# A change to a kernel

A Trainium2 kernel in Tile. Each change is traced through the code before it is run; then its result is given, and at the end why.

## The inputs

From the reference program:

~~~python
D_MODEL = 1024
BATCH = 1
SEQ = 512
DEPTH = 1
D_FOURIER = D_MODEL // 2
FOURIER_GROUPS = 4
D_SSM = D_MODEL // 2
SSM_GROUP = 16
SSM_GROUPS = D_SSM // SSM_GROUP
SSM_STATE = 64
N_DIRECTIONS = 2
DT_MIN = 1e-3
DT_MAX = 1e-1
N_BRANCHES = 2
D_IN = D_FOURIER + D_SSM + N_BRANCHES * D_MODEL
N_EXPERTS = 16
D_EXPERT = 2816
EC_CAPACITY = 2
PLE_DIM = 256
RMS_EPS = 1e-6
kernel_name = 'hybrid_fourier_s5_expert_choice_block'
_drawn_inputs = setup_inputs
def setup_inputs(seed: int = 0) -> dict:
    key = jax.random.key(seed)
    ks = jax.random.split(key, 24)
    def nrm(k, shape, scale):
        return jax.random.normal(k, shape, jnp.float32) * scale
    L = DEPTH
    G, N = SSM_GROUPS, SSM_STATE
    return {
        'x': nrm(ks[0], (BATCH, SEQ, D_MODEL), 1.0),
        'p': nrm(ks[1], (DEPTH, BATCH, SEQ, PLE_DIM), 1.0),
        'g_mix': 1.0 + nrm(ks[2], (L, D_MODEL), 0.01),
        'w_in': nrm(ks[3], (L, D_MODEL, D_IN), D_MODEL ** -0.5),
        'w_fourier': nrm(ks[4], (L, D_FOURIER, D_MODEL), D_FOURIER ** -0.5),
        'ssm_a_re': -0.5 + nrm(ks[5], (L, N_DIRECTIONS, G, N), 0.01),
        'ssm_a_im': math.pi * jnp.arange(N, dtype=jnp.float32) + nrm(ks[6], (L, N_DIRECTIONS, G, N), 0.01),
        'ssm_log_dt': jax.random.uniform(ks[7], (L, N_DIRECTIONS, G), jnp.float32,
                                         math.log(DT_MIN), math.log(DT_MAX)),
        'ssm_b_re': nrm(ks[8], (L, N_DIRECTIONS, G, N, SSM_GROUP), (2 * SSM_GROUP) ** -0.5),
        'ssm_b_im': nrm(ks[9], (L, N_DIRECTIONS, G, N, SSM_GROUP), (2 * SSM_GROUP) ** -0.5),
        'ssm_c_re': nrm(ks[10], (L, N_DIRECTIONS, G, SSM_GROUP, N), SSM_STATE ** -0.5),
        'ssm_c_im': nrm(ks[11], (L, N_DIRECTIONS, G, SSM_GROUP, N), SSM_STATE ** -0.5),
        'ssm_d': nrm(ks[12], (L, D_SSM), 1.0),
        'w_glu': nrm(ks[13], (L, D_SSM, 2 * D_MODEL), D_SSM ** -0.5),
        'w_out': nrm(ks[14], (L, D_MODEL, D_MODEL), D_MODEL ** -0.5),
        'g_ffn': 1.0 + nrm(ks[15], (L, D_MODEL), 0.01),
        'w_router': nrm(ks[16], (L, D_MODEL, N_EXPERTS), D_MODEL ** -0.5),
        'w_exp_gate': nrm(ks[17], (L, N_EXPERTS, D_MODEL, D_EXPERT), D_MODEL ** -0.5),
        'w_exp_up': nrm(ks[18], (L, N_EXPERTS, D_MODEL, D_EXPERT), D_MODEL ** -0.5),
        'w_exp_down': nrm(ks[19], (L, N_EXPERTS, D_EXPERT, D_MODEL), D_EXPERT ** -0.5),
        'g_ple': 1.0 + nrm(ks[20], (L, D_MODEL), 0.01),
        'w_ple_gate': nrm(ks[21], (L, D_MODEL, D_MODEL), D_MODEL ** -0.5),
        'w_ple_proj': nrm(ks[22], (L, PLE_DIM, D_MODEL), PLE_DIM ** -0.5),
        'g_final': 1.0 + nrm(ks[23], (D_MODEL,), 0.01),
    }
def setup_inputs(seed=0):
    import zlib
    import numpy as np
    out = dict(_drawn_inputs(seed))
    spreads = {}
    factors = {'g_mix': 7.202,
     'ssm_a_re': 27.376,
     'ssm_b_re': 3.505,
     'ssm_b_im': 3.344,
     'ssm_c_re': 3.53,
     'ssm_c_im': 3.298,
     'g_ffn': 6.582,
     'g_ple': 64.0,
     'g_final': 33.876,
     'w_ple_gate': 3.059}
    for name, (base, spread) in spreads.items():
        noise = np.random.default_rng([zlib.crc32(name.encode()), seed]).standard_normal(out[name].shape)
        drawn = base * np.exp(spread * noise) if base else spread * noise
        out[name] = __import__('jax').numpy.asarray(drawn.astype(out[name].dtype))
    for name, factor in factors.items():
        out[name] = (out[name] * factor).astype(out[name].dtype)
    return out
~~~

## The kernel

This version passes the check below. Parts that the changes do not touch are left out, as marked.

~~~python
import math
from contextlib import ExitStack, contextmanager
import numpy as np
import concourse.bass as bass
import concourse.tile as tile
from concourse import mybir
from concourse._compat import with_exitstack
F32 = mybir.dt.float32
F32R = mybir.dt.float32r
BF16 = mybir.dt.bfloat16
I32 = mybir.dt.int32
AF = mybir.ActivationFunctionType
OP = mybir.AluOpType
AX = mybir.AxisListType
PSUM = bass.MemoryType.PSUM
DRAM = bass.MemoryType.DRAM
SEQ = 512
D = 1024
DIN = 3072
# ... lines 20 to 25 stand in the diff
def token_of():
    part = np.arange(128)
    return (8 * (part % 64) + 4 * (part // 64))[:, None] + np.arange(4)[None, :]
def fourier_positions():
    c = np.arange(64)
    pos = [8 * c[:32], 8 * c[:32] + 4]
    for t in (1, 2, 3):
        pos.append(8 * c + t)
    pos.append(np.array([256]))
    return np.concatenate(pos)
def host_constants():
    tok = token_of()
    k = fourier_positions()
    ang = 2.0 * np.pi * ((tok[:, :, None] * k[None, None, :]) % SEQ) / SEQ
    seq = np.concatenate([np.cos(ang), np.sin(ang[:, :, 1:256])], axis=2)
    ch = np.arange(128)
    a2 = 2.0 * np.pi * ((ch[:, None] * ch[None, :]) % 128) / 128
    chan = np.concatenate([np.cos(a2), np.sin(a2)], axis=1) / 128.0
    cols = tok.T.reshape(-1)
    before = tok[:, :, None] > cols[None, None, :]
    slot = np.tile(np.arange(64), (128, 2))
    return {
        "seq_table": seq.astype(np.float32),
# ... lines 49 to 54 stand in the diff
def exp_sin_cos_coefficients():
    h = np.linspace(1e-3, np.pi / 2, 4001)
    xs = h * h
    s = np.polynomial.polynomial.polyfit(xs, (np.sin(h) / h - 1.0) / xs, 5, w=xs)
    c = np.polynomial.polynomial.polyfit(xs, (np.cos(h) - 1.0 + xs / 2) / (xs * xs), 4, w=xs * xs)
    return list(s), list(c)
SIN_C, COS_C = exp_sin_cos_coefficients()
MAGIC = 12582912.0
LOG2E = 1.4426950408889634
LN2_HI = 0.693359375
LN2_LO = -2.12194440054690583e-4
TWO_PI = 2.0 * math.pi
PI_1 = 6.28125
PI_2 = float(np.float32(1.9353071795864769e-3).view(np.int32) & ~0xFFF) and float(
    np.int32(np.float32(1.9353071795864769e-3).view(np.int32) & ~0xFFF).view(np.float32))
PI_3 = TWO_PI - PI_1 - PI_2
def dap(t, off, ap):
    return bass.AP(tensor=t.tensor, offset=t.offset + off, ap=[list(a) for a in ap])
def bview(a, dims):
    return bass.AP(tensor=a.tensor, offset=a.offset, ap=[list(a.ap[0])] + [list(d) for d in dims])
@with_exitstack
def block_kernel(ctx, tc, ins, cst, out, n_exp=NE, dbg=None, upto="end"):
    nc = tc.nc
    V, S, T, Q, GP = nc.vector, nc.scalar, nc.tensor, nc.sync, nc.gpsimd
    dbg = dbg or {}
    def dump(name, ap, idx=None):
        if name in dbg:
# ... lines 82 to 93 stand in the diff
                kw["bufs"] = bufs
# ... lines 95 to 100 stand in the diff
        old = tc.cur_priority
        tc.cur_priority = lanes.get(base, base)
        yield
        lanes[base] = tc.cur_priority
        tc.cur_priority = old
    URGENT, MAIN, BACK = 10000, 1000000, 2000000
    PREP = MAIN + 30
    tc.cur_priority = MAIN
# ... lines 109 to 115 stand in the diff
    GP.memset(mhalf, -0.5)
    warm = ctile([P, 1], "warm")
    S.activation(warm, mhalf, AF.Square)
    ident = ctile([P, P], "ident")
    def split(src, hi, lo):
        S.copy(hi, src)
        V.tensor_tensor(lo, src, hi.bitcast(F32), OP.subtract)
    def mm3(ps, lh, ll, rh, rl, first, last):
        T.matmul(ps, lh, rh, start=first, stop=False)
        T.matmul(ps, lh, rl, start=False, stop=False)
        T.matmul(ps, ll, rh, start=False, stop=last)
    wpool = Scope("wpool")
    def wchunk(parts, a, n):
        uid[0] += 1
        raw = wpool([P, 1024], f"raw{uid[0]}", bufs=3, tag="raw")
        hl = wpool([P, 2, 1024], f"hl{uid[0]}", F32R, bufs=2, tag="hl")
        rv = raw[:, :a * n].rearrange("p (a n) -> p a n", a=a)
        for c0, cols, ap in parts:
            Q.dma_start(rv[:, :, c0:c0 + cols] if cols != n else rv, ap)
        hi, lo = hl[:, 0, :a * n], hl[:, 1, :a * n]
        split(raw[:, :a * n], hi, lo)
        return (hi.rearrange("p (a n) -> p a n", a=a), lo.rearrange("p (a n) -> p a n", a=a))
    x = ins["x"]
    def load_x(dst, b, halves=(0, 1)):
        for h in halves:
            Q.dma_start(dst[64 * h:64 * h + 64, :], dap(x, (4 * h + b) * D, [[8 * D, 64], [1, D]]))
    def rms_small(pool, ss, name):
        v = pool(list(ss.shape), name + "v")
        V.tensor_scalar(v, ss, D * EPS, None, OP.add)
        r = pool(list(ss.shape), name + "r")
        GP.tensor_tensor(r, v, bview(mhalf[:], [[0, ss.shape[1]]]), OP.pow)
        return r
    gates = Scope("gates")
    fpool = Scope("fpool")
# ... lines 150 to 163 left out
    with lane(PREP):
# ... lines 165 to 199 left out
        def exp_exact(dst, src, name):
            xc, kf, r, pl = (s32(name + z, tag="e" + z) for z in "xkrp")
# ... lines 202 to 214 left out
        zr, zi, er = s32("zr"), s32("zi"), s32("er")
# ... lines 216 to 261 left out
        def cmul(orr, oi, ar, ai, br, bi, shape, neg_bi=False):
# ... lines 263 to 265 left out
            kw = dict(zip("abc", shape))
            kw.pop("abc"[len(shape) - 1])
            ta = ctmp([P, 512], f"ta{uid[0]}", tag="ta")[:, :n].rearrange(pat, **kw)
            tb = ctmp([P, 512], f"tb{uid[0]}", tag="tb")[:, :n].rearrange(pat, **kw)
# ... lines 270 to 272 left out
            ta = ctmp([P, 512], f"tc{uid[0]}", tag="ta")[:, :n].rearrange(pat, **kw)
            tb = ctmp([P, 512], f"td{uid[0]}", tag="tb")[:, :n].rearrange(pat, **kw)
# ... lines 275 to 282 left out
        PG, PH = sp([P, 2, 8, G], "PG"), sp([P, 2, 8, G], "PH")
# ... lines 284 to 306 left out
        junk = xs([P, D], f"junk{b}", tag="junk")
        ss = xs([P, 1], f"ss{b}")
        S.activation(junk, xt[b], AF.Square, accum_out=ss)
# ... lines 310 to 323 left out
        wh, wl = wchunk([(0, P, dap(w_in, c0, [[DIN, P], [P * DIN, 8], [1, P]]))], 8, P)
        ps = bank()
        for db in range(8):
# ... lines 327 to 329 left out
        ps = zblock(512 + j * P)
# ... lines 331 to 340 left out
        raw = wpool([P, 1024], f"seqraw{i}", tag="raw", bufs=3)
# ... lines 342 to 353 left out
    for k in range(8):
        g0 = 4 * k
        gT = gt([P, 2, 4, P], f"gT{k}", tag="gT")
# ... lines 357 to 361 left out
        with lane(URGENT):
# ... lines 363 to 380 left out
            src = ps[:].rearrange("p (r g c) -> p r g c", r=2, g=4)
# ... lines 382 to 389 left out
        for g0 in range(0, G, 4):
# ... lines 391 to 405 left out
    tg = gates([P, 16, 512], "tg")
    for j in range(16):
        ps = zblock(1024 + j * P)
# ... lines 409 to 411 left out
    pss = [bank() for _ in range(4)]
    for i in range(4):
        wh, wl = wchunk([(0, 512, dap(w_in, 2 * i * P * DIN, [[DIN, P], [P * DIN, 2], [1, 512]]))], 2, 512)
        for b in range(4):
            for j in range(2):
                db = 2 * i + j
                bs = slice(b * P, (b + 1) * P)
# ... lines 419 to 422 left out
    four = Scope("four")
    def four1(g):
        ps = bank()
# ... lines 426 to 433 left out
    for g in range(4):
# ... lines 435 to 437 left out
        pp, pq = bank(), bank()
# ... lines 439 to 443 left out
        ft = four([P, 512], f"ft{g}", tag="ft", bufs=1)
# ... lines 445 to 459 left out
    for i in range(4):
        wh, wl = wchunk([(0, 256, dap(w_f, 256 * i, [[D, P], [P * D, 4], [1, 256]]))], 4, 256)
# ... lines 462 to 470 left out
    with lane(URGENT):
# ... lines 472 to 481 left out
        eye = rt([P, 16], "eye")
# ... lines 483 to 485 left out
        for qb in range(4):
            ps = bank("s")
            for qi in range(2):
                c0 = qi * 240
# ... lines 490 to 513 left out
        ypool = Scope("ypool")
# ... lines 515 to 520 left out
        for r in range(2):
            S.copy(SP_[:64, r, :, 1:64], st[:64, 0:63, r].rearrange("p c g -> p g c"))
            V.tensor_copy(SP_[64:, r, :, 0:63], st[64:, 62::-1, r].rearrange("p c g -> p g c"))
        for pb in range(2):
            Y = yp2([P, 8, 8, 16], f"Y{pb}", tag="Y", bufs=2)
            for qh in range(2):
                ps = bank("s")
                for qi in range(4):
                    q = 8 * pb + 4 * qh + qi
                    cc = slice(qi * P, qi * P + P)
                    for n in range(3):
                        for hf in range(2):
# ... lines 533 to 535 left out
                            T.matmul(ps[64 * hf:64 * hf + 64, cc], lh, rh, start=n == 0, stop=n == 2)
                S.copy(Y[:, :, 4 * qh:4 * qh + 4].rearrange("p t q o -> p q t o"),
                       ps[:].rearrange("p (q t o) -> p q t o", q=4, t=8))
            for hh in range(2):
                ps = bank("s")
                for b in range(4):
                    T.transpose(ps[:, b * P:b * P + P], Y[:, 4 * hh + b].rearrange("p q o -> p (q o)"), ident)
                yg = yp2([P, 2, 4, 64], f"yg{pb}{hh}", tag="yg", bufs=2)
                S.activation(yg[:].rearrange("p h b c -> p b h c"), ps[:].rearrange("p (b h c) -> p b h c", b=4, h=2),
                             AF.Gelu_apprx_tanh)
                for hf in range(2):
                    k = 2 * hf + pb
                    sl = [t[:, k].rearrange("p (b h c) -> p b h c", b=4, h=2)[:, :, hh] for t in (yH, yL)]
                    if "yg" in dbg:
                        dump("yg", yg[:, hf], (k, slice(None), hh))
                    split(yg[:, hf], sl[0], sl[1])
    yp2.close()
    tmp_.close()
    cp.close()
# ... lines 555 to 582 stand in the diff
                        for w, nm in ((wg_, "g"), (wu_, "u")):
                            yield (e, nm, u, i), dap(w, e * D * FE + 2 * i * P * FE + f0,
                                                     [[FE, P], [P * FE, 2], [1, 2 * n2]]), 2 * n2
                else:
# ... lines 587 to 612 stand in the diff
                         for h in range(2)], 4, 256)
        pv, pg_ = bank(), bank()
        for h, ps in ((1, pg_), (0, pv)):
# ... lines 616 to 622 stand in the diff
        V.tensor_tensor(ta, ta, tg[:, j], OP.add)
# ... lines 624 to 828 stand in the diff
        "w_exp_down", "g_ple", "w_ple_gate", "w_ple_proj", "g_final"]
def kernel(**inputs):
    import concourse.bacc as _bacc
    from concourse.bass_utils import run_bass_kernel_spmd as _run
    nc = _bacc.Bacc("TRN2", target_bir_lowering=False, num_devices=1)
    arrays, ins, cst = {}, {}, {}
    for name in _INS:
        a = np.ascontiguousarray(inputs[name])
        arrays[f"in_{name}_dram"] = a
        ins[name] = nc.dram_tensor(f"in_{name}_dram", a.shape, mybir.dt.from_np(a.dtype), kind="ExternalInput").ap()
    for name, a in host_constants().items():
        arrays[f"const_{name}_dram"] = a
        cst[name] = nc.dram_tensor(f"const_{name}_dram", a.shape, mybir.dt.from_np(a.dtype),
                                   kind="ExternalInput").ap()
    out = nc.dram_tensor("out_0_dram", (1, SEQ, D), F32, kind="ExternalOutput").ap()
    with tile.TileContext(nc) as tc:
        block_kernel(tc, ins, cst, out)
    r = _run(nc, [arrays], core_ids=[0])
    return r.results[0]["out_0_dram"]
~~~

## The check

Each version is built for the chip and then run in the instruction-level simulator with its race detector on. The run must end, and the outputs must be finite and agree with the reference within bounds. A version can fail by a data race, a semaphore race, a deadlock, NaN or inf, wrong values, a read of memory that it has not written, or a refusal by the build. The simulator fills memory that was never written with NaN and refuses most reads of bytes that still belong to an earlier tile. Tile gives a tile its slot at its first write; tiles of one tag take their slots in the order in which the code first writes them, while other ready work may be reordered; a deadlock over slots is found when the kernel is built.

## Change 1, to the kernel above

~~~diff
--- before.py
+++ after.py
@@ -20,6 +20,8 @@
 G = 32
 NST = 64
 NE = 16
+REDO = 7
+SLACK = 1.2
 FE = 2816
 EPS = 1e-6
 P = 128
@@ -49,6 +51,10 @@
         "chan_table": chan.astype(np.float32),
         "before": before.astype(np.float32),
         "slot": slot.astype(np.float32),
+        "row2": (2 * tok[:, :, None]).astype(np.float32),
+        "half": (np.arange(128) // 64).astype(np.float32)[:, None],
+        "pair": np.tile(np.eye(64, dtype=np.float32), (2, 2)),
+        "four": np.tile(np.eye(32, 16, dtype=np.float32), (4, 1)),
         "ident": np.eye(128, dtype=np.float32),
         "eye16": np.tile(np.eye(16, dtype=np.float32), (8, 1)),
     }
@@ -82,12 +88,13 @@
             d = dbg[name]
             Q.dma_start(d if idx is None else d[idx], ap)
     const = ctx.enter_context(tc.tile_pool(name="const", bufs=1))
-    psum = ctx.enter_context(tc.tile_pool(name="psum", bufs=4, space=PSUM))
     dram = ctx.enter_context(tc.tile_pool(name="dram", bufs=1, space=DRAM))
     class Scope:
-        def __init__(self, name, side="left", bufs=1):
+        def __init__(self, name, side="left", bufs=1, **kw):
+            if not kw:
+                kw["side"] = side
             self.es = ExitStack()
-            self.p = self.es.enter_context(tc.tile_pool(name=name, bufs=bufs, side=side))
+            self.p = self.es.enter_context(tc.tile_pool(name=name, bufs=bufs, **kw))
         def __call__(self, shape, name, dt=F32, bufs=None, tag=None):
             kw = {}
             if bufs is not None:
@@ -95,6 +102,7 @@
             return self.p.tile(list(shape), dt, name=name, tag=tag or name, **kw)
         def close(self):
             self.es.close()
+    psum = Scope("psum", bufs=4, space=PSUM)
     lanes = {}
     @contextmanager
     def lane(base):
@@ -109,7 +117,7 @@
     uid = [0]
     def bank(tag="m"):
         uid[0] += 1
-        return psum.tile([P, 512], F32, name=f"ps{tag}{uid[0]}", tag="ps" + tag)
+        return psum([P, 512], f"ps{tag}{uid[0]}", tag="ps" + tag)
     def ctile(shape, name, dt=F32):
         return const.tile(list(shape), dt, name=name, tag=name)
     mhalf = ctile([P, 1], "mhalf")
@@ -555,28 +563,30 @@
     su.close()
     sp.close()
     if upto == "y":
-        for s in (ypool, gates, wpool):
+        for s in (ypool, gates, wpool, psum):
             s.close()
         return
     res = Scope("res", side="right")
     xr = res([P, 4, D], "xr")
-    RA, RB = 8, 6
-    ring_a = Scope("ring_a", side="right", bufs=RA)
-    ring_b = []
-    seq = [0]
-    def load_tile(ap, n):
-        i = seq[0]
-        seq[0] += 1
-        s = i % (RA + RB) if ring_b or i < RA else None
-        pool = ring_a if s < RA else ring_b[0]
-        t = pool([P, 2, D], f"w{i}", tag="w")
-        Q.dma_start(t[:, :, :n], ap)
-        return t
+    ring = Scope("ring", side="right")
+    free = [(ring, f"w{i}") for i in range(14)]
     UNITS = ((0, 512), (1024, 512), (2048, 384))
+    NB = max(n_exp - REDO, 1)
     wg_, wu_, wd_ = ins["w_exp_gate"], ins["w_exp_up"], ins["w_exp_down"]
+    def rows(w, k0):
+        return dap(w, k0 * P * D, [[D, P], [P * D, 2], [1, D]])
     def weight_stream():
         for e in range(n_exp):
             for kind, u in (("gu", 0), ("gu", 1), ("d", 0), ("gu", 2), ("d", 1), ("d", 2)):
+                if e == NB - 1 and (kind, u) == ("d", 1):
+                    for key in (("p", 0), ("sel", 0), ("fin", 0)):
+                        yield key, None, 0
+                    yield ("pp", 0), rows(ins["w_ple_proj"], 0), D
+                if e == NB and (kind, u) == ("gu", 1):
+                    for key in (("all", 0),):
+                        yield key, None, 0
+                    for i in range(4):
+                        yield ("pg", i), rows(ins["w_ple_gate"], 2 * i), D
                 f0, n2 = UNITS[u]
                 if kind == "gu":
                     for i in range(4):
@@ -587,26 +597,38 @@
                     for j in range(n2 // P):
                         yield (e, "d", u, j), dap(wd_, e * FE * D + (f0 + j * P) * D,
                                                   [[D, P], [n2 * D, 2], [1, D]]), D
-        for i in range(4):
-            yield ("pg", i), dap(ins["w_ple_gate"], 2 * i * P * D, [[D, P], [P * D, 2], [1, D]]), D
-        yield ("pp", 0), dap(ins["w_ple_proj"], 0, [[D, P], [P * D, 2], [1, D]]), D
     stream = weight_stream()
-    wt = {}
+    wt, home, on_take = {}, {}, {}
+    def prefetch(n=1):
+        for _ in range(n):
+            if not free:
+                return
+            item = next(stream, None)
+            if item is None:
+                return
+            key, ap, cols = item
+            t = take(key)
+            if ap is not None:
+                Q.dma_start(t[:, :, :cols], ap)
+            elif key in on_take:
+                on_take[key](t)
+    def take(key):
+        pool, tag = home[key] = free.pop(0)
+        uid[0] += 1
+        t = pool([P, 2, D], f"w{uid[0]}", F32R if tag == "hl" else F32, tag=tag, bufs=2 if tag == "hl" else 1)
+        wt[key] = t[:].bitcast(F32) if tag == "hl" else t[:]
+        return wt[key]
     def get_w(key):
-        while key not in wt:
-            k, ap, n = next(stream)
-            wt[k] = load_tile(ap, n)
-        return wt.pop(key)
-    def prefetch(n):
-        for _ in range(n):
-            try:
-                k, ap, m = next(stream)
-            except StopIteration:
-                return
-            wt[k] = load_tile(ap, m)
-    mpool = Scope("mpool")
-    mH = mpool([P, 8, 512], "mH", F32R)
-    mL = mpool([P, 8, 512], "mL", F32R)
+        return wt[key]
+    def done(key):
+        free.append(home.pop(key))
+        del wt[key]
+        prefetch()
+    mixed = []
+    for i in range(4):
+        t = take(("m", i)).bitcast(F32R).rearrange("p a (s n) -> p a s n", s=2)
+        mixed += [(t[:, a, 0], t[:, a, 1]) for a in range(2)]
+    wide = take(("wide", 0))
     w_glu = ins["w_glu"]
     for j in range(8):
         wh, wl = wchunk([(128 * h, P, dap(w_glu, j * P + D * h, [[2 * D, P], [P * 2 * D, 4], [1, P]]))
@@ -616,7 +638,8 @@
             cs_ = slice(h * P, h * P + P)
             for k in range(4):
                 mm3(ps, wh[:, k, cs_], wl[:, k, cs_], yH[:, k], yL[:, k], k == 0, k == 3)
-        ta = mpool([P, 512], f"mta{j}", tag="mta", bufs=2)
+        mh, ml = mixed[j]
+        ta = ml.bitcast(F32)
         S.activation(ta, pg_, AF.Tanh, scale=0.5)
         V.scalar_tensor_tensor(ta, ta, 1.0, pv, OP.add, OP.mult)
         V.scalar_tensor_tensor(ta, tg[:, 8 + j], 1.0, ta, OP.add, OP.mult)
@@ -624,205 +647,488 @@
         load_x(xr[:, j // 2], j // 2, (j % 2,))
         prefetch(1)
         dump("m", ta, j)
-        split(ta, mH[:, j], mL[:, j])
+        split(ta, mh, ml)
+    ypool.close()
+    gates.close()
+    ex = Scope("ex")
+    aff = ex([P, 4, 17], "aff")
     w_out = ins["w_out"]
+    def ordered():
+        return tc.manual_schedule(engines={mybir.EngineType.PE})
+    def rstd(pool, ss, c, name, bufs=4):
+        v = pool([P, 1], name + "v", tag="rsv", bufs=bufs)
+        V.tensor_scalar(v, ss, c / D, c * EPS, OP.mult, OP.add)
+        r = pool([P, 1], name + "r", tag="rsr", bufs=bufs)
+        GP.tensor_tensor(r, v, mhalf, OP.pow)
+        return r
+    g16 = ex([16, P], "g16")
+    gT = ex([P, 16], "gT")
+    wr = ex([P, 8, 32], "wr")
+    affT = ex([16, 512], "affT")
+    hs = ex([P, 4, D], "hs")
+    before = ex([P, 4, 512], "before", BF16)
+    slot = ex([P, P], "slot")
+    Q.dma_start(g16[0:8], dap(ins["g_ffn"], 0, [[P, 8], [1, P]]))
+    Q.dma_start(g16[8:16], dap(ins["g_ple"], 0, [[P, 8], [1, P]]))
+    V.memset(wr, 0.0)
+    Q.dma_start(wr[:, :, :16], dap(ins["w_router"], 0, [[16, P], [16 * P, 8], [1, 16]]))
+    four = ex([P, 16], "four")
+    Q.dma_start(four, cst["four"])
+    Q.dma_start(slot, cst["slot"])
+    Q.dma_start(aff[:, :, 16:17], cst["row2"])
+    GP.dma_start(before, cst["before"])
+    def junk(n):
+        uid[0] += 1
+        return ex([P, 1024], f"junk{uid[0]}", BF16, tag="junk", bufs=1)[:, :n]
     pss = [[bank("ms"[h]) for h in range(2)] for _ in range(4)]
-    for k in range(8):
-        wh, wl = wchunk([(0, D, dap(w_out, k * P * D, [[D, P], [P * D, 1], [1, D]]))], 1, D)
+    def wout(k, b, wh, wl):
         for h in (1, 0):
-            for b in range(4):
-                hs_ = slice(512 * h, 512 * h + 512)
-                bs = slice(b * P, b * P + P)
-                mm3(pss[b][h], mH[:, k, bs], mL[:, k, bs], wh[:, 0, hs_], wl[:, 0, hs_], k == 0, k == 7)
+            hs_ = slice(512 * h, 512 * h + 512)
+            bs = slice(b * P, b * P + P)
+            mm3(pss[b][h], mixed[k][0][:, bs], mixed[k][1][:, bs], wh[:, 0, hs_], wl[:, 0, hs_], k == 0, k == 7)
+    def wout_chunk(k):
+        return wchunk([(0, D, dap(w_out, k * P * D, [[D, P], [P * D, 1], [1, D]]))], 1, D)
+    banks = {}
+    def route1(b):
+        xb = xr[:, b]
+        for h in (1, 0):
+            hs_ = slice(512 * h, 512 * h + 512)
+            V.scalar_tensor_tensor(xb[:, hs_], pss[b][h], 0.25, xb[:, hs_], OP.mult, OP.add)
+        ss = ex([P, 1], f"rss{b}", tag="rss", bufs=4)
+        S.activation(junk(D), xb, AF.Square, accum_out=ss)
+        r = rstd(ex, ss, 1.0, f"rr{b}")
+        xT = wide[:, b % 2].rearrange("p (a n) -> p a n", a=8)
+        pb = [bank("m"), bank("s")]
+        for j in (1, 0):
+            for q in range(4):
+                db = 4 * j + q
+                T.transpose(pb[j][:, q * P:(q + 1) * P], xb[:, db * P:(db + 1) * P], ident)
+            (V.tensor_copy if j else S.copy)(xT[:, 4 * j:4 * j + 4].rearrange("p a n -> p (a n)"), pb[j])
+        banks[b] = (pb, xT, r)
+    def route2(b):
+        pb, xT, r = banks[b]
+        for j in (1, 0):
+            for i in range(4):
+                T.matmul(pb[1][32 * i:32 * i + 32, :P], wr[:, 4 * j + i], xT[:, 4 * j + i], start=j == 1, stop=j == 0,
+                         tile_position=(0, 32 * i))
+        lt = ex([P, P], f"lt{b}", tag="lt", bufs=2)
+        V.tensor_copy(lt, pb[1][:, :P])
+        banks[b] += (lt,)
+    def route3(b):
+        pb, xT, r, lt = banks[b]
+        pl = pb[0][:, :16]
+        T.matmul(pl, lt, four, start=True, stop=True)
+        mx = ex([P, 1], f"mx{b}", tag="mx", bufs=4)
+        V.tensor_reduce(mx, pl, AX.X, OP.max)
+        V.scalar_tensor_tensor(mx, mx, -1.0, r, OP.mult, OP.mult)
+        sm = ex([P, 1], f"sm{b}", tag="sm", bufs=4)
+        S.activation(aff[:, b, :16], pl, AF.Exp, bias=mx, scale=r, accum_out=sm)
+        V.reciprocal(sm, sm)
+        V.tensor_scalar(aff[:, b, :16], aff[:, b, :16], sm, None, OP.mult)
+    def route4(b):
+        pt = banks[b][0][1][:16, P:2 * P]
+        T.transpose(pt, aff[:, b, :16], ident)
+        V.tensor_copy(affT[:, b * P:(b + 1) * P], pt)
+    def first_row(b):
+        ps, c0 = (row_a, b * P) if b < 3 else (row_b, 0)
+        T.matmul(ps[:, c0:c0 + P], bview(ident[0:16, 0:1], [[0, P]]), affT[:, b * P:(b + 1) * P], start=True, stop=True)
+    def count(rk, row, b, e, c0, c1, copy=None):
+        V.tensor_scalar(junk(c1 - c0), row, aff[:, b, e:e + 1], None, OP.is_gt, OP.add, accum_out=rk[:, 0:1])
+        eng, row, dump_ = (V, row, junk(c1 - c0)) if copy is None else (GP, copy[:, c0:c1], eq[:, c0:c1])
+        eng.scalar_tensor_tensor(dump_, row, aff[:, b, e:e + 1], before[:, b, c0:c1], OP.is_equal, OP.mult,
+                                 accum_out=rk[:, 1:2])
+    ps = bank()
+    T.transpose(ps[:, :16], g16, ident[:16, :16])
+    V.tensor_copy(gT, ps[:, :16])
+    V.tensor_tensor(wr[:, :, :16], wr[:, :, :16], bview(gT[:, 0:8], [[1, 8], [0, 16]]), OP.mult)
+    S.activation(warm, mixed[7][0][:, 0:1].bitcast(F32), AF.Exp, scale=0.0)
+    for k in range(6):
+        wh, wl = wout_chunk(k)
+        for b in range(4):
+            wout(k, b, wh, wl)
+        if k % 2:
+            done(("m", k // 2))
+    c6, c7 = wout_chunk(6), wout_chunk(7)
+    OHS = {0: ex([P, 4, P], "oh0", tag="oh", bufs=2)}
+    rk = ex([P, 4, 4], "rk_first")
+    row_s = ex([P, 512], "row_first", tag="ht", bufs=2)
+    eq = ex([P, 1024], "eq_first", BF16, tag="xg", bufs=1)
+    def normal(b):
+        S.mul(hs[:, b], xr[:, b], banks[b][2])
+    if 1:
+        wout(6, 0, *c6)
+        wout(7, 0, *c7)
+        wout(6, 1, *c6)
+        wout(7, 1, *c7)
+        route1(0)
+        wout(6, 2, *c6)
+        wout(7, 2, *c7)
+        route2(0)
+        route1(1)
+        wout(6, 3, *c6)
+        route3(0)
+        route2(1)
+        wout(7, 3, *c7)
+        route4(0)
+        normal(0)
+        route3(1)
+        route1(2)
+        row_a = bank("m")
+        first_row(0)
+        route1(3)
+        route4(1)
+        normal(1)
+        route2(2)
+        row_b = bank("m")
+        first_row(1)
+        route3(2)
+        route2(3)
+        route4(2)
+        route3(3)
+        first_row(2)
+        S.copy(row_s[:, 0:384], row_a[:, 0:384])
+        for b in range(3):
+            count(rk[:, b, 0:2], row_a[:, 0:384], b, 0, 0, 384, row_s)
+        route4(3)
+        first_row(3)
+    S.copy(row_s[:, 384:512], row_b[:, 0:P])
     for b in range(4):
-        for h in range(2):
-            hs_ = slice(512 * h, 512 * h + 512)
-            V.scalar_tensor_tensor(xr[:, b, hs_], pss[b][h], 0.25, xr[:, b, hs_], OP.mult, OP.add)
+        count(rk[:, b, 2:4], row_b[:, 0:P], b, 0, 384, 512, row_s)
+        if b == 3:
+            count(rk[:, b, 0:2], row_a[:, 0:384], b, 0, 0, 384, row_s)
+        rs = ex([P, 1], f"rks{b}", tag="rks", bufs=4)
+        V.tensor_reduce(rs, rk[:, b], AX.X, OP.add)
+        V.tensor_scalar(OHS[0][:, b], slot, rs, None, OP.is_equal)
+    normal(2)
+    normal(3)
     dump("x1", xr)
-    for s in (mpool, ypool, gates, wpool):
-        s.close()
+    dump("aff", aff[:, :, :16])
     if upto == "x1":
-        for s in (ring_a, res):
+        for s in (ex, wpool, ring, res, psum):
             s.close()
         return
-    ex = Scope("ex")
-    ring_b.append(Scope("ring_b", bufs=RB))
-    prefetch(RB)
-    hs = ex([P, 4, D], "hs")
-    g16 = ex([16, P], "g16")
-    Q.dma_start(g16[0:8], dap(ins["g_ffn"], 0, [[P, 8], [1, P]]))
-    Q.dma_start(g16[8:16], dap(ins["g_ple"], 0, [[P, 8], [1, P]]))
-    before = ex([P, 4, 512], "before", BF16)
-    GP.dma_start(before, cst["before"])
-    slot = ex([P, P], "slot")
-    Q.dma_start(slot, cst["slot"])
-    gfB = ex([P, D], "gfB")
-    Q.dma_start(gfB, dap(ins["g_final"], 0, [[0, P], [1, D]]))
-    wr = ex([P, 8, 16], "wr")
-    Q.dma_start(wr, dap(ins["w_router"], 0, [[16, P], [16 * P, 8], [1, 16]]))
-    ps = bank()
-    T.transpose(ps[:, :16], g16, ident[:16, :16])
-    gT = ex([P, 16], "gT")
-    V.tensor_copy(gT, ps[:, :16])
-    V.tensor_tensor(wr, wr, bview(gT[:, 0:8], [[1, 8], [0, 16]]), OP.mult)
-    aff = ex([P, 4, 16], "aff")
-    affT = ex([16, 512], "affT")
-    psT = bank()
-    for b in range(4):
-        xb = xr[:, b]
-        junk = ex([P, D], f"jk{b}", tag="jk", bufs=1)
-        ss = ex([P, 1], f"rss{b}", tag="rss", bufs=2)
-        S.activation(junk, xb, AF.Square, accum_out=ss)
-        r = rms_small(ex, ss, f"rr{b}")
-        V.tensor_scalar(r, r, 32.0, None, OP.mult)
-        V.tensor_scalar(hs[:, b], xb, r, None, OP.mult)
-        xT = ex([P, 8, P], f"xT{b}", tag="xT", bufs=2)
-        for j in range(2):
-            ps = bank()
-            for q in range(4):
-                db = 4 * j + q
-                T.transpose(ps[:, q * P:(q + 1) * P], xb[:, db * P:(db + 1) * P], ident)
-            (S.copy if j else V.tensor_copy)(xT[:, 4 * j:4 * j + 4].rearrange("p a n -> p (a n)"), ps)
-        pl = bank()
-        for db in range(8):
-            T.matmul(pl[:, :16], xT[:, db], wr[:, db], start=db == 0, stop=db == 7)
-        mx = ex([P, 1], f"mx{b}", tag="mx", bufs=2)
-        V.tensor_reduce(mx, pl[:, :16], AX.X, OP.max)
-        V.scalar_tensor_tensor(mx, mx, -1.0, r, OP.mult, OP.mult)
-        sm = ex([P, 1], f"sm{b}", tag="sm", bufs=2)
-        S.activation(aff[:, b], pl[:, :16], AF.Exp, bias=mx, scale=r, accum_out=sm)
-        V.reciprocal(sm, sm)
-        V.tensor_scalar(aff[:, b], aff[:, b], sm, None, OP.mult)
-        T.transpose(psT[:16, b * P:(b + 1) * P], aff[:, b], ident)
-    V.tensor_copy(affT, psT[:16])
-    dump("aff", aff)
-    for e in range(n_exp):
-        ps = bank()
-        T.matmul(ps, bview(ident[0:16, e:e + 1], [[0, P]]), affT, start=True, stop=True)
-        rk = ex([P, 2, 4], f"rk{e}", tag="rk", bufs=2)
-        oh = ex([P, 4, P], f"oh{e}", tag="oh", bufs=2)
-        for b in range(4):
-            jk = ex([P, 512], f"rj{e}_{b}", tag="rj", bufs=2)
-            V.tensor_scalar(jk, ps, aff[:, b, e:e + 1], None, OP.is_gt, OP.add, accum_out=rk[:, 0, b:b + 1])
-            jk = ex([P, 512], f"rq{e}_{b}", tag="rj", bufs=2)
-            V.scalar_tensor_tensor(jk, ps, aff[:, b, e:e + 1], before[:, b], OP.is_equal, OP.mult,
-                                   accum_out=rk[:, 1, b:b + 1])
-        V.tensor_tensor(rk[:, 0], rk[:, 0], rk[:, 1], OP.add)
-        for b in range(4):
-            V.tensor_scalar(oh[:, b], slot, rk[:, 0, b:b + 1], None, OP.is_equal)
-        ps = bank()
+    XGT = {}
+    def tb():
+        return bank("s")
+    def select(e, src, dst):
+        ps = tb()
         for b in range(4):
             for h in range(2):
-                T.matmul(ps[64 * h:64 * h + 64], oh[:, b, 0:64], hs[:, b, 512 * h:512 * h + 512],
+                T.matmul(ps[64 * h:64 * h + 64], OHS[e][:, b, 0:64], src[:, b, 512 * h:512 * h + 512],
                          start=b == 0, stop=b == 3)
+            if b < 3:
+                yield 0.9
+        S.copy(dst, ps)
+        yield 0.9
+    def turned(xT, ps, g0):
+        V.tensor_tensor(xT, ps[:].rearrange("p (j h s) -> p j h s", j=4, h=2),
+                        bview(gT[:, g0:g0 + 8], [[1, 4], [4, 2], [0, 64]]), OP.mult)
+    def gather(e):
         xg = ex([P, 512], f"xg{e}", tag="xg", bufs=1)
-        S.copy(xg, ps)
-        ps = bank()
+        yield from select(e, hs, xg)
+        ps = tb()
         for j in range(4):
             T.transpose(ps[:, j * P:(j + 1) * P], xg[:, j * P:(j + 1) * P], ident)
-        xgT = ex([P, 4, 2, 64], f"xgT{e}", tag="xgT", bufs=2)
-        V.tensor_tensor(xgT, ps[:].rearrange("p (j h s) -> p j h s", j=4, h=2),
-                        bview(gT[:, 0:8], [[1, 4], [4, 2], [0, 64]]), OP.mult)
-        ps = bank()
+        XGT[e] = ex([P, 4, 2, 64], f"xgT{e}", tag="xgT", bufs=2)
+        turned(XGT[e], ps, 0)
+        yield 0.5
+    for _ in gather(0):
+        pass
+    dump("hs", hs)
+    dump("oh", OHS[0])
+    dump("xgT", XGT[0][:].rearrange("p a b c -> p (a b c)"))
+    psum.close()
+    psum = Scope("psx", bufs=1, space=PSUM)
+    def xbank(tag, n):
+        uid[0] += 1
+        return psum([P, 512], f"px{uid[0]}", tag="p" + tag, bufs=n)
+    def tb():
+        return xbank("t", 3)
+    free.extend([(wpool, "hl")] * 2)
+    done(("m", 3))
+    done(("wide", 0))
+    prefetch(2)
+    raw = [wpool([P, 1024], f"xraw{i}", F32R if i < 2 else F32, tag="raw", bufs=3) for i in range(3)]
+    yhl, oT, hids = (t[:].rearrange("p (a n) -> p a n", a=2) for t in raw)
+    V.memset(oT.bitcast(F32), 0.0)
+    IDX, PY = {}, {}
+    def rank(e):
+        ps = tb()
+        T.matmul(ps, bview(ident[0:16, e:e + 1], [[0, P]]), affT, start=True, stop=True)
+        oh = OHS[e] = ex([P, 4, P], f"oh{e}", tag="oh", bufs=2)
         for b in range(4):
-            T.transpose(ps[:, b * P:(b + 1) * P], oh[:, b], ident)
-        ohT = ex([P, 512], f"ohT{e}", tag="ohT", bufs=2)
-        S.copy(ohT, ps)
-        hidT = ex([P, 11, P], f"hidT{e}", tag="hidT", bufs=2)
-        py = [bank(), bank()]
-        def gate_up(u):
-            f0, n2 = UNITS[u]
-            pg, pu = bank(), bank()
-            for i in range(4):
-                for nm, pp in (("g", pg), ("u", pu)):
-                    w = get_w((e, nm, u, i))
-                    for a in range(2):
-                        db = 2 * i + a
-                        for h in range(2):
-                            T.matmul(pp[64 * h:64 * h + 64, :n2], xgT[:, db % 4, db // 4],
-                                     w[:, a, h * n2:h * n2 + n2], start=db == 0, stop=db == 7)
-            t = ex([P, 512], f"ht{e}_{u}", tag="ht", bufs=1)
-            S.activation(t[:, :n2], pg[:, :n2], AF.Tanh, scale=0.5)
-            V.scalar_tensor_tensor(t[:, :n2], t[:, :n2], 1.0, pg[:, :n2], OP.add, OP.mult)
-            hid = ex([P, 512], f"hid{e}_{u}", tag="hid", bufs=1)
-            V.scalar_tensor_tensor(hid[:, :n2], t[:, :n2], 0.5, pu[:, :n2], OP.mult, OP.mult)
-            ps = bank()
-            nb = n2 // P
-            for j in range(nb):
-                T.transpose(ps[:, j * P:(j + 1) * P], hid[:, j * P:(j + 1) * P], ident)
-            S.copy(hidT[:, 4 * u:4 * u + nb].rearrange("p a n -> p (a n)"), ps[:, :n2])
-        def down(u):
-            f0, n2 = UNITS[u]
-            nb = n2 // P
-            for j in range(nb):
-                w = get_w((e, "d", u, j))
+            rk = ex([P, 2], f"rk{e}_{b}", tag="rk", bufs=4)
+            count(rk, ps, b, e, 0, 512)
+            V.tensor_tensor(rk[:, 0:1], rk[:, 0:1], rk[:, 1:2], OP.add)
+            V.tensor_scalar(oh[:, b], slot, rk[:, 0:1], None, OP.is_equal)
+        yield 0.9
+    def onehot_t(e):
+        ps = tb()
+        for b in range(4):
+            T.transpose(ps[:, b * P:(b + 1) * P], OHS[e][:, b], ident)
+        S.copy(oT[0:64, 0], ps[0:64])
+        S.copy(oT[64:128, 1], ps[64:128])
+        yield 0.5
+    HID = {}
+    def gate_up(e, u):
+        f0, n2 = UNITS[u]
+        pg, pu = xbank("g", 4), xbank("g", 4)
+        for i in range(4):
+            for nm, pp in (("g", pg), ("u", pu)):
+                w = get_w((e, nm, u, i))
+                for a in range(2):
+                    db = 2 * i + a
+                    for h in range(2):
+                        T.matmul(pp[64 * h:64 * h + 64, :n2], XGT[e][:, db % 4, db // 4],
+                                 w[:, a, h * n2:h * n2 + n2], start=db == 0, stop=db == 7)
+                done((e, nm, u, i))
+            yield 2
+        t = ex([P, 512], f"ht{e}_{u}", tag="ht", bufs=2)
+        S.activation(t[:, :n2], pg[:, :n2], AF.Tanh, scale=0.5)
+        V.scalar_tensor_tensor(t[:, :n2], t[:, :n2], 1.0, pg[:, :n2], OP.add, OP.mult)
+        hid = hids[:, u % 2]
+        V.scalar_tensor_tensor(hid[:, :n2], t[:, :n2], 0.5, pu[:, :n2], OP.mult, OP.mult)
+        HID[u] = hid
+    HT = {}
+    def turn_hidden(e, u):
+        n2 = UNITS[u][1]
+        nb = n2 // P
+        ps = tb()
+        for j in range(nb):
+            T.transpose(ps[:, j * P:(j + 1) * P], HID[u][:, j * P:(j + 1) * P], ident)
+        hT = HT[u] = ex([P, 4, P], f"hT{e}_{u}", tag="hT", bufs=2)
+        S.copy(hT[:, :nb].rearrange("p a n -> p (a n)"), ps[:, :n2])
+    def down(e, u):
+        nb = UNITS[u][1] // P
+        hT = HT[u]
+        if u == 0:
+            PY[e] = xbank("y", 1)
+        for j in range(nb):
+            w = get_w((e, "d", u, j))
+            for h in range(2):
                 for dh in range(2):
-                    for h in range(2):
-                        T.matmul(py[dh][64 * h:64 * h + 64], hidT[:, 4 * u + j, 64 * h:64 * h + 64],
-                                 w[:, h, 512 * dh:512 * dh + 512],
-                                 start=u == 0 and j == 0, stop=u == 2 and j == nb - 1)
-        gate_up(0)
-        gate_up(1)
-        down(0)
-        gate_up(2)
-        down(1)
-        down(2)
-        ysb = ex([P, D], f"y{e}", tag="y", bufs=1)
-        S.copy(ysb[:, 0:512], py[0])
-        V.tensor_copy(ysb[:, 512:1024], py[1])
+                    T.matmul(PY[e][64 * dh:64 * dh + 64], hT[:, j, 64 * h:64 * h + 64],
+                             w[:, h, 512 * dh:512 * dh + 512],
+                             start=u == 0 and j == 0 and h == 0, stop=u == 2 and j == nb - 1 and h == 1)
+            done((e, "d", u, j))
+            yield 1
+    def scatter(e):
         for b in range(4):
             for dh in range(2):
-                ps = bank()
+                ps = tb()
                 hs_ = slice(512 * dh, 512 * dh + 512)
-                T.matmul(ps, ohT[:, b * P:(b + 1) * P], ysb[:, hs_], start=True, stop=True)
+                for i in range(2):
+                    T.matmul(ps, oT[:, dh, b * P:(b + 1) * P], yhl[:, i], start=i == 0, stop=i == 1)
                 V.scalar_tensor_tensor(xr[:, b, hs_], ps, aff[:, b, e:e + 1], xr[:, b, hs_], OP.mult, OP.add)
-    dump("x2", xr)
-    pt = ex([P, 4, 256], "pt", tag="xT", bufs=2)
-    for h in range(2):
-        Q.dma_start(pt[64 * h:64 * h + 64], dap(ins["p"], 4 * h * 256, [[8 * 256, 64], [256, 4], [1, 256]]))
-    pT = ex([P, 2, 512], "pT", tag="xT", bufs=2)
-    for k in range(2):
-        ps = bank()
-        for b in range(4):
-            T.transpose(ps[:, b * P:(b + 1) * P], pt[:, b, k * P:(k + 1) * P], ident)
-        S.copy(pT[:, k], ps)
-    wpg = [get_w(("pg", i)) for i in range(4)]
-    wpp = get_w(("pp", 0))
-    for b in range(4):
+                yield 0.45
+        if e >= NB:
+            background.append(redo_finish(e))
+        if 0 <= e - NB + 1 < 4:
+            background.append(finish_block(e - NB + 1))
+    out2 = dap(out, 0, [[512, 2 * SEQ], [1, 512]])
+    def fin(c0, c1):
+        return get_w(("fin", 0)).rearrange("p a n -> p (a n)")[:, c0:c1]
+    def g_all():
+        return fin(0, D)
+    def g_sel():
+        return fin(D, D + 512)
+    def pair():
+        return fin(D + 512, D + 640)
+    def p_sel():
+        return fin(D + 640, D + 768)
+    def half():
+        return fin(D + 768, D + 769)
+    def p_rows():
+        return get_w(("p", 0))[:, 0].rearrange("p (b n) -> p b n", b=4)
+    def p_turned():
+        return get_w(("p", 0))[:, 1].rearrange("p (k n) -> p k n", k=2)
+    def x_sel(e):
+        return get_w(("sel", 0))[:, e % 2, 0:512]
+    def e_sel(e):
+        return get_w(("sel", 0))[:, e % 2, 512:1024]
+    def load_p(t):
+        for h in range(2):
+            hp = slice(64 * h, 64 * h + 64)
+            Q.dma_start(p_rows()[hp], dap(ins["p"], 4 * h * 256, [[8 * 256, 64], [256, 4], [1, 256]]))
+    def load_fin(t):
+        for h in range(2):
+            hp = slice(64 * h, 64 * h + 64)
+            Q.dma_start(g_sel()[hp], dap(ins["g_final"], 512 * h, [[0, 64], [1, 512]]))
+        Q.dma_start(g_all(), dap(ins["g_final"], 0, [[0, P], [1, D]]))
+        Q.dma_start(pair(), cst["pair"])
+        Q.dma_start(half(), cst["half"])
+    on_take[("p", 0)] = load_p
+    on_take[("fin", 0)] = load_fin
+    def turn_p():
+        for k in range(2):
+            ps = tb()
+            for b in range(4):
+                T.transpose(ps[:, b * P:(b + 1) * P], p_rows()[:, b, k * P:(k + 1) * P], ident)
+            S.copy(p_turned()[:, k], ps)
+            yield 0.5
+    def finish_block(b):
         xb = xr[:, b]
-        junk = ex([P, D], f"fjk{b}", tag="jk", bufs=1)
-        ss = ex([P, 1], f"fss{b}", tag="rss", bufs=2)
-        S.activation(junk, xb, AF.Square, accum_out=ss)
-        r = rms_small(ex, ss, f"fr{b}")
-        V.tensor_scalar(r, r, 16.0, None, OP.mult)
-        xT = hs[:, b].rearrange("p (a n) -> p a n", a=8)
+        xT = get_w(("all", 0))[:, 0].rearrange("p (a n) -> p a n", a=8)
+        o = get_w(("all", 0))[:, 1]
+        ss = ex([P, 1], f"fss{b}", tag="rss", bufs=4)
+        S.activation(junk(D), xb, AF.Square, accum_out=ss)
         for j in range(2):
-            ps = bank()
+            ps = tb()
             for q in range(4):
                 db = 4 * j + q
                 T.transpose(ps[:, q * P:(q + 1) * P], xb[:, db * P:(db + 1) * P], ident)
             V.tensor_tensor(xT[:, 4 * j:4 * j + 4], ps[:].rearrange("p (a n) -> p a n", a=4),
                             bview(gT[:, 8 + 4 * j:12 + 4 * j], [[1, 4], [0, P]]), OP.mult)
+            yield 0.5
+        r = rstd(ex, ss, 4.0, f"fr{b}")
         for dh in range(2):
             hs_ = slice(512 * dh, 512 * dh + 512)
-            pg, pe = bank(), bank()
+            pe = tb()
             for k in range(2):
-                T.matmul(pe, pT[:, k, b * P:(b + 1) * P], wpp[:, k, hs_], start=k == 0, stop=k == 1)
+                T.matmul(pe, p_turned()[:, k, b * P:(b + 1) * P], get_w(("pp", 0))[:, k, hs_],
+                         start=k == 0, stop=k == 1)
+            t0 = ex([P, 512], f"fe{b}{dh}", tag="dt", bufs=1)
+            S.mul(t0, pe, 0.5)
+            yield 1.8
+            pg = tb()
             for db in range(8):
-                T.matmul(pg, xT[:, db], wpg[db // 2][:, db % 2, hs_], start=db == 0, stop=db == 7)
-            t = ex([P, 512], f"ft{b}{dh}", tag="ht", bufs=1)
+                T.matmul(pg, xT[:, db], get_w(("pg", db // 2))[:, db % 2, hs_], start=db == 0, stop=db == 7)
+                if db < 7:
+                    yield 0.9
+            t = ex([P, 512], f"ft{b}{dh}", tag="ht", bufs=2)
             S.activation(t, pg, AF.Tanh, scale=r)
-            V.scalar_tensor_tensor(t, t, 1.0, pe, OP.add, OP.mult)
-            V.scalar_tensor_tensor(xb[:, hs_], t, 0.5, xb[:, hs_], OP.mult, OP.add)
-        ss = ex([P, 1], f"gss{b}", tag="rss", bufs=2)
-        junk = ex([P, D], f"gjk{b}", tag="jk", bufs=1)
-        S.activation(junk, xb, AF.Square, accum_out=ss)
-        r = rms_small(ex, ss, f"gr{b}")
-        V.tensor_scalar(r, r, 32.0, None, OP.mult)
-        V.scalar_tensor_tensor(xb, xb, r, gfB, OP.mult, OP.mult)
+            V.scalar_tensor_tensor(t, t, 1.0, t0, OP.add, OP.mult)
+            V.tensor_tensor(o[:, hs_], t, xb[:, hs_], OP.add)
+            yield 0.9
+        ss = ex([P, 1], f"gss{b}", tag="rss", bufs=4)
+        S.activation(junk(D), o, AF.Square, accum_out=ss)
+        r = rstd(ex, ss, 1.0, f"gr{b}")
+        V.scalar_tensor_tensor(o, o, r, g_all(), OP.mult, OP.mult)
         for h in range(2):
-            Q.dma_start(dap(out, (4 * h + b) * D, [[8 * D, 64], [1, D]]), xb[64 * h:64 * h + 64])
-    for s in (ring_b[0], ex, ring_a, res):
+            GP.dma_start(dap(out, (4 * h + b) * D, [[8 * D, 64], [1, D]]), o[64 * h:64 * h + 64])
+    def redo_rows(e):
+        while e - 2 in pending:
+            yield step(background)
+        pending.add(e)
+        yield from select(e, xr, x_sel(e))
+        ps = tb()
+        for k in range(2):
+            for b in range(4):
+                T.matmul(ps[:, k * 64:k * 64 + 64], p_rows()[:, b, k * P:(k + 1) * P], OHS[e][:, b, 0:64],
+                         start=b == 0, stop=b == 3)
+        for b in range(4):
+            T.matmul(ps[:, 128:130], OHS[e][:, b], aff[:, b, e:17:16 - e], start=b == 0, stop=b == 3)
+        iv, ix = IDX[e] = ex([P, 2], f"iv{e}", tag="iv", bufs=2), ex([P, 1], f"ix{e}", I32, tag="ix", bufs=2)
+        V.tensor_copy(iv, ps[:, 128:130])
+        V.tensor_scalar(ix, iv[:, 1:2], half(), 1023.0, OP.add, OP.min)
+        S.copy(p_sel(), ps[:, :128])
+        yield 1.2
+        ps = tb()
+        for k in range(2):
+            for dh in range(2):
+                T.matmul(ps[64 * dh:64 * dh + 64], p_sel()[:, 64 * k:64 * k + 64],
+                         get_w(("pp", 0))[:, k, 512 * dh:512 * dh + 512], start=k == 0, stop=k == 1)
+        S.mul(e_sel(e), ps, 0.5)
+        yield 1.8
+    def redo_add(e):
+        V.scalar_tensor_tensor(x_sel(e), PY[e], IDX[e][0][:, 0:1], x_sel(e), OP.mult, OP.add)
+    def redo_finish(e):
+        x_ = x_sel(e)
+        ss = ex([P, 1], f"dss{e}", tag="dss", bufs=2)
+        S.activation(junk(512), x_, AF.Square, accum_out=ss)
+        ps = tb()
+        for j in range(4):
+            T.transpose(ps[:, j * P:(j + 1) * P], x_[:, j * P:(j + 1) * P], ident)
+        xT = ex([P, 4, 2, 64], f"xT{e}", tag="dxT", bufs=1)
+        turned(xT, ps, 8)
+        yield 0.5
+        pg, pr = tb(), tb()
+        for db in range(8):
+            for dh in range(2):
+                T.matmul(pg[64 * dh:64 * dh + 64], xT[:, db % 4, db // 4],
+                         get_w(("pg", db // 2))[:, db % 2, 512 * dh:512 * dh + 512], start=db == 0, stop=db == 7)
+            if db == 0:
+                T.matmul(pr[:, :1], pair(), ss, start=True, stop=True)
+                r = rstd(ex, pr[:, :1], 4.0, f"dr{e}")
+            if db < 7:
+                yield 0.9
+        t = ex([P, 512], f"dt{e}", tag="dt", bufs=1)
+        S.activation(t, pg, AF.Tanh, scale=r)
+        V.scalar_tensor_tensor(t, t, 1.0, e_sel(e), OP.add, OP.mult)
+        V.tensor_tensor(x_, x_, t, OP.add)
+        ss = ex([P, 1], f"es{e}", tag="dss", bufs=2)
+        S.activation(junk(512), x_, AF.Square, accum_out=ss)
+        yield 2.0
+        pr = tb()
+        T.matmul(pr[:, :1], pair(), ss, start=True, stop=True)
+        r = rstd(ex, pr[:, :1], 1.0, f"er{e}")
+        V.scalar_tensor_tensor(t, x_, r, g_sel(), OP.mult, OP.mult)
+        GP.indirect_dma_start(out=out2, out_offset=bass.IndirectOffsetOnAxis(ap=IDX[e][1][:, :1], axis=0),
+                              in_=t, in_offset=None)
+        pending.discard(e)
+        yield 0.2
+    foreground, background, pending = [], [], set()
+    budget = [0.0]
+    def step(queue):
+        while queue:
+            t = next(queue[0], None)
+            if t is not None:
+                return t
+            queue.pop(0)
+        return None
+    def spend(n):
+        budget[0] = min(budget[0] + SLACK * n, 2.0)
+        while budget[0] > 0:
+            t = step(foreground)
+            if t is None:
+                t = step(background)
+            if t is None:
+                return
+            budget[0] -= t
+    def flush(queue):
+        while step(queue) is not None:
+            pass
+    def main(gen, *at):
+        for i, n in enumerate(gen):
+            if at and at[0] == i:
+                at[1](*at[2:])
+            spend(n)
+    with ordered():
+        for e in range(n_exp):
+            if e == NB:
+                foreground.append(turn_p())
+            main(gate_up(e, 0))
+            flush(foreground)
+            if e:
+                foreground.append(scatter(e - 1))
+            if e + 1 < n_exp:
+                foreground.append(rank(e + 1))
+                foreground.append(onehot_t(e))
+            if e >= NB:
+                foreground.append(redo_rows(e))
+            if e + 1 < n_exp:
+                foreground.append(gather(e + 1))
+            main(gate_up(e, 1), 1, turn_hidden, e, 0)
+            main(down(e, 0))
+            main(gate_up(e, 2), 1, turn_hidden, e, 1)
+            main(down(e, 1), 1, turn_hidden, e, 2)
+            flush(foreground)
+            main(down(e, 2))
+            if "py%d" % e in dbg:
+                pyd = ex([P, 512], f"pyd{e}")
+                S.copy(pyd, PY[e])
+                dump("py%d" % e, pyd)
+            if e >= NB:
+                redo_add(e)
+            if e + 1 < n_exp:
+                S.copy(yhl[:, 0], PY[e])
+                V.tensor_tensor(yhl[:, 1], PY[e], yhl[:, 0].bitcast(F32), OP.subtract)
+        dump("x2", xr)
+        flush(background)
+        background.append(redo_finish(n_exp - 1))
+        flush(background)
+    psum.close()
+    for s in (ex, wpool, ring, res):
         s.close()
 _INS = ["x", "p", "g_mix", "w_in", "w_fourier", "ssm_a_re", "ssm_a_im", "ssm_log_dt", "ssm_b_re", "ssm_b_im",
         "ssm_c_re", "ssm_c_im", "ssm_d", "w_glu", "w_out", "g_ffn", "w_router", "w_exp_gate", "w_exp_up",
~~~

### Trace

1. Hunks in order.
- Constants: `REDO`, `SLACK`, and tables `row2` (128,4,1), `half` (128,1), `pair` (128,128), `four` (128,16).
- `Scope` takes `space`, and `psum` becomes a closable Scope.
- `ring` has 14 tags `w0..w13`, bufs 1. `free`, `take`, `done` and `prefetch` replace the two rings.
- `mixed` and `wide` lie in ring tiles, not `mpool`.
- Routing is `route1..route4`, with K split over four column tiles.
- Expert 0 is ranked early from `row_a` and `row_b`.
- PSUM is reopened as `psx`: `pt` 3, `pg` 4, `py` 1.
- The expert loop uses generators under `manual_schedule` for PE. `finish_block` stores whole blocks, and `redo_finish` overwrites rows by indirect DMA.

2. Space, in bytes per partition, padded to 32.
- `ex`: aff 288, g16 512, gT 64, wr 1024, affT 2048, hs 16384, before 4096, slot 512, four 64, junk 2048, lt 1024, oh 4096, rk_first 64, ht 4096, xg 2048, xgT 4096, hT 4096, dt 2048, dxT 2048.
- Small `ex` tags: rss, rsv, rsr, mx, sm, rks and rk at 128 each (896); iv, ix, dss at 64 each (192). `ex` totals 51744.
- Others: xr 16384, ring 114688, wpool 12288 + 16384, const seen 576.
- The sum is 212064 against about 212,800 (about 208 KiB), leaving about 750 bytes. Lines 109 to 115 stand in the diff and add only `mhalf`, already in const, so this fits.
- In the GLU phase: ring 114688, xr 16384, wpool 28672, tg 32768, yH/yL about 16384, const 576, making 209472. That fits on the printed lines.

3. Ring bookkeeping. w0–w3 go to m and w4 to wide, leaving 9 free. Eight `prefetch(1)` leave w13. `done(("m",0))` appends w0 and pops w13; m1 pops w0; m2 pops w1. After the two `hl` entries, m3, wide and `prefetch(2)`, one entry stays free, so 15 tiles are in use. Is m closed early? `done(("m", k // 2))` runs after `wout` of odd k, and m3 closes after c6 and c7. The old readers hold the slot through the tile release.

4. Can `get_w` miss a key? Stream order (gu0, gu1, d0, gu2, d1, d2) matches `main(...)` order, and `for i`, `for nm` match inside. NB = 16 − 7 = 9. At e = 8, before d1, four keys become permanent (11 remain). At e = 9, before gu1, five more do (6 remain). After gate_up(9,0) the stream is 11 entries past it: all, pg0–3, and six of gu1. `finish_block(0)` starts only after scatter(8), in that later phase, so its keys exist. `on_take` is filled long before e = 8.

5. Routing banks, not under `ordered()`. Tag m: pss0..3, then pb0, pb1, pb2, row_a, pb3, row_b. row_a is first written after route3(0) has read `pl` in pb0[0], so a slot is free without waiting for route1(3). The live set later is row_a, pb2, pb3, row_b, which is four. Tag s: pb[1] follows each pss[b][1] and is free after route4.

6. `route2`: each quadrant i gets j = 1 with start and j = 0 with stop. The Trainium skill's PSUM page makes groups in different quadrants of one bank independent, so the second adds. `wr` columns 16–31 are zeroed by `V.memset(wr, 0.0)`, so every row of `lt` is finite, and `four` sums the quadrants. `first_row` restarts in one bank, but each column block is finished in one matmul, and `first_mm` clears bits rather than data.

7. Early rank: `rk` has 16 cells. b = 0..2 fill [0:2] before and [2:4] after; b = 3 fills both. All are written before `tensor_reduce`. GpSimd receives `row_s`, `before`, `eq`, `aff` and `rk`, all SBUF, so no PSUM operand reaches it. `rstd` on `pr` first passes through a VectorE op into SBUF.

8. In-place `split(ta, mh, ml)` with `ta = ml.bitcast(F32)`: the copy reads first, then lo overwrites the same elements one for one. That is an exact overlap, not a shifted one.

9. Expert PSUM: 3 + 4 + 1 = 8 banks. Can PE order block on `pt`? Held across yields: one `select` bank in the foreground and one `pg` in the background (that queue is sequential). The third is transient, for turn_hidden, scatter, rank or pr, and V or S frees it without needing later PE work. At `pr`: select, pg, pr make three. With slots taken from a free pool, no cycle forms. `py`: PY[e+1] waits for the yhl copies or `redo_add(e)`, whose x_sel was flushed earlier.

10. `scatter(e-1)` reads oT and yhl. `onehot_t(e)` is queued after it, and yhl is rewritten after `flush(foreground)`. oT's two off halves come from `V.memset(oT.bitcast(F32), 0.0)`, so no unwritten read. Whether the builder dislikes an F32 memset feeding an F32R matmul is not shown, and the Trainium skill does not say.

11. `oh`, bufs 2: OHS[e+1] displaces OHS[e-1], whose readers ended in iteration e−1. `hT`, bufs 2: u2 takes u0's slot after down 0. `hids[:, u % 2]` is reused only after its transposes.

12. `redo_rows`: `aff[:, b, e:17:16 - e]` gives {9,16} at e = 9, {10,16} at 10, {15,16} at 15, always two columns. ix = 2·tok + half, at most 1023, and `out2` has 1024 rows of 512. Slots are unique, so no row repeats within one DMA. Can `yield step(background)` yield None and drop the generator? If e−2 is pending, `redo_finish(e-2)` was appended by scatter(e−2) in iteration e−1, so the queue is nonempty.

13. Values. Finish scale c = 4 gives half of rstd, matching tanh(z/2); `t0` and `e_sel` carry 0.5. Does a scatter between pieces of `finish_block` spoil rows? Only rows chosen by that later expert, and its `redo_finish` is queued afterwards. Background order is fb0, redo9, fb1, redo10, fb2, redo11, fb3, redo12…15. fb1 reads xr with expert 9 already scattered, and expert 15 is added by `redo_add`.

14. Overlapping stores to `out`: `GP.dma_start(dap(out, ...` and `GP.indirect_dma_start(out=out2`. Being on one queue does not order them, by the DMA page of the Trainium skill; a completion wait is needed. Both name the same DRAM tensor, and Tile is described as tracking WAW and making all semaphores. If that covers `out`, program order is the right order; the printed lines do not show otherwise.

15. Weighing: no certain fault was found. Residual risks are the margin of about 750 bytes, the F32R memset, and the DRAM overlap. The riskiest new access is the indirect store over rows that `finish_block` wrote; it closes on Tile's write-after-write tracking of `out.tensor` through `dap(out, 0, [[512, 2 * SEQ], [1, 512]])`. The forecast is a pass, with a DRAM race as the likeliest alternative.

Verdict before the run: it passes the check (chance of passing: 72 in 100).

### Result

The version was refused by the build.

~~~text
ValueError: I-3461: Engine Pool is invalid for TensorScalarPtr instruction. Must be DVE. A scalar_tensor_tensor runs only on the Vector engine (DVE), and the compiler refuses the program. Use nc.vector.scalar_tensor_tensor
  line 1151, in kernel: block_kernel(tc, ins, cst, out)
  line 791, in block_kernel: count(rk[:, b, 0:2], row_a[:, 0:384], b, 0, 0, 384, row_s)
  line 738, in count: eng.scalar_tensor_tensor(dump_, row, aff[:, b, e:e + 1], before[:, b, c0:c1], OP.is_equal, OP.mult,
~~~

## Trying a fix

The message refuses a `scalar_tensor_tensor` on Pool, because that instruction runs only on the Vector engine. Its line 791 is the call `count(rk[:, b, 0:2], row_a[:, 0:384], b, 0, 0, 384, row_s)`. The argument `row_s` makes `copy` non-None, so the added line `eng, row, dump_ = ...` picks `GP`, and line 738 issues the instruction there. Step 7 checked only that the operands lie in SBUF, not whether the engine has the instruction. The `[:, b, 2:4]` calls and the b = 3 call take the same branch; `rank` passes no copy and stays on `V`. The repair has to issue the tie count on `V` while keeping the early ranking and its SBUF copy. Inside `count` one edit covers every caller. The other printed `GP` compute calls are `memset` and `tensor_tensor`.

~~~diff
--- before.py
+++ after.py
@@ -735,7 +735,7 @@
     def count(rk, row, b, e, c0, c1, copy=None):
         V.tensor_scalar(junk(c1 - c0), row, aff[:, b, e:e + 1], None, OP.is_gt, OP.add, accum_out=rk[:, 0:1])
-        eng, row, dump_ = (V, row, junk(c1 - c0)) if copy is None else (GP, copy[:, c0:c1], eq[:, c0:c1])
-        eng.scalar_tensor_tensor(dump_, row, aff[:, b, e:e + 1], before[:, b, c0:c1], OP.is_equal, OP.mult,
-                                 accum_out=rk[:, 1:2])
+        row, dump_ = (row, junk(c1 - c0)) if copy is None else (copy[:, c0:c1], eq[:, c0:c1])
+        V.scalar_tensor_tensor(dump_, row, aff[:, b, e:e + 1], before[:, b, c0:c1], OP.is_equal, OP.mult,
+                               accum_out=rk[:, 1:2])
     ps = bank()
     T.transpose(ps[:, :16], g16, ident[:16, :16])
~~~

Every `scalar_tensor_tensor` in `count` now goes to `V`, with the same operands, values and tiles, so the refusal ends and no space total or slot count changes. `row_s` and `eq` keep their readers and writers, and both SBUF inputs start at partition 0. The build stopped before the expert loop, so a hidden fault may follow: the margin of about 750 bytes, the F32 `memset` of `oT` before an F32R matmul, slot order, or the indirect store. These keep the chance moderate. Chance of passing: 66 in 100.

The patched version was refused by the build.

~~~text
DOES NOT COMPILE: [INTERNAL_ERROR] [NCC_INLA001] Unhandled exception with message: === BIR verification failed ===
Reason: Instruction output is consumed by FP32r matmult I-3052 but is not rounded to FP32r
Instruction: I-2716
Opcode: Activation
Instruction Source: (Activation: I-2716)Source Kernel "kernel:"File "kernel.py",line 643
Output index: 0
Argument AP:
Access Pattern: [[2048,128],[1,512]]
Offset: 512
Memory Location: {w148_2679}@SB<0,98272>(128x8192)#Internal DebugInfo: <w148_2679||[128, 2, 1024]>
[cut]
~~~

### A second try, on top of the first

The Pool refusal is gone; another fault that it hid now shows. The verifier refuses an Activation output that the FP32r matmult I-3052 consumes without rounding. Line 643 is `S.activation(ta, pg_, AF.Tanh, scale=0.5)`: the tile is [128, 2, 1024], and offset 512 with 512 elements is `t[:, 0, 1]`, an `ml`. The change's line `ta = ml.bitcast(F32)` puts plain F32 results there. Although `split` later overwrites them rounded, the check rejects the earlier writer. The repair has to give `ta` F32 bytes that no F32R matmul reads; `wide` is held and idle until `route1`, so it costs no space. `V.memset(oT.bitcast(F32), 0.0)` may be the same slip, since `scatter` reads `oT` as F32R. To be safe, its zeros are written through an F32R output, as `split` writes `lo`. The message is cut after its memory location.

~~~diff
--- before.py
+++ after.py
@@ -640,5 +640,5 @@
                 mm3(ps, wh[:, k, cs_], wl[:, k, cs_], yH[:, k], yL[:, k], k == 0, k == 3)
         mh, ml = mixed[j]
-        ta = ml.bitcast(F32)
+        ta = wide[:, j % 2, 0:512]
         S.activation(ta, pg_, AF.Tanh, scale=0.5)
         V.scalar_tensor_tensor(ta, ta, 1.0, pv, OP.add, OP.mult)
@@ -851,5 +851,5 @@
     raw = [wpool([P, 1024], f"xraw{i}", F32R if i < 2 else F32, tag="raw", bufs=3) for i in range(3)]
     yhl, oT, hids = (t[:].rearrange("p (a n) -> p a n", a=2) for t in raw)
-    V.memset(oT.bitcast(F32), 0.0)
+    V.tensor_tensor(oT, hs[:, 0:2, 0:512], hs[:, 0:2, 0:512], OP.subtract)
     IDX, PY = {}, {}
     def rank(e):
~~~

After the patch `mh`, `ml`, `oT` and `yhl` are written only through F32R outputs, and `wide` feeds only F32 matmuls. Space and ring counts stay as they were. Each half of `wide` is reused after `split` has read it, and `route1` overwrites it later; Tile orders both. `hs` is finite and fully written, so the difference is zero. The new risk is small. The failed step is late in the build, so allocation has passed, but the simulator may still find a race at the stores to `out` or wrong values. Chance of passing: 77 in 100.

The patched version passed the check.

The pass confirms that both refusals are gone; the patched version was not run on a chip. The patch cures them: the tie count runs on `V`, and the F32 results leave `ml`. In the order of the code the second move changes no value that a matmul reads; it meets the verifier's rule about who writes those bytes. It gives up GpSimd's share, so the two `S.copy` fills of `row_s` could go too, with `V` reading the rows from PSUM. Reusing two halves of `wide` adds some order. No run tested the `oT` hunk alone, so its need is not proven.

## Why change 1 failed

The rule that decides the first refusal comes from the builder's message: a `scalar_tensor_tensor` runs only on the Vector engine. Operand memory plays no part. Before the change every printed call of it was on `V`; `rank(e)`, which omits `copy`, still is.

The second rule comes from the verifier: an Activation that writes bytes that an F32R matmul consumes has to write them rounded, through an F32R output. In this run it refused an earlier F32 writer although `split` overwrites the same bytes rounded, so a later rounded overwrite did not excuse the earlier one. In the order of the code the matmuls would have read only what `split` left there. Before the change `ta` was a tile of its own in `mpool`, tag `mta`, while `mL` was written only by `split`.

On a chip. The build refuses this version, so no program exists and nothing reaches a chip.

The trace in hindsight. Step 7 is where the first fault was missed: its sentence on GpSimd is true but stops at where the operands lie, assuming that GpSimd has the instruction. The printed code offered the warning: every other `scalar_tensor_tensor`, in the old lines and the new, is called on `V`. The `eng` variable was the only place where this operation changed engine.

Step 8 missed the second. Its in-place argument holds for the values, but it did not ask what the verifier makes of F32 writes into `ml`. Step 10 raised that very question for `oT` and did not carry it back to `ta`.

Step 15 inherits both omissions: its residual risks name the F32R memset, but neither the engine of the tie count nor `ta`.

The `ex` sum of 51744, the whole of 212064 and the ring count of 15 tiles in use recount correctly on the printed lines. The patched version kept those totals and passed, so neither the margin of about 750 bytes, nor the PSUM slots, nor the overlapping stores to `out` failed the check.

To carry over. When a change moves an instruction to another engine, by name or through a variable such as `eng`, check that the engine accepts that instruction, not only that its operands lie in memory it can reach; the builder allows `scalar_tensor_tensor` on the Vector engine alone. When it reuses the bytes of an F32R operand as F32 scratch, check every writer of those bytes, not only the last.
